# A change to a kernel

A Trainium2 kernel in raw Bass for eight cores. Each change is traced through the code before it is run; then its result is given, and at the end why.

## The inputs

From the reference program:

~~~python
D_MODEL = 2048
BATCH = 4
SEQ = 2048
DEPTH = 1
DEC_BATCH = 128
DEC_SEQ = 8
PAST_LEN = 16384
PAGE_SIZE = 128
N_META = 16
CONV_W = 3
D_CONV = D_MODEL // 2
GLA_HEADS = 4
GLA_DK = (D_MODEL // 2) // GLA_HEADS
GLA_DV = D_MODEL // GLA_HEADS
GATE_RANK = 16
GATE_TAU = 16.0
GLA_CHUNK = 16
D_FF = 5632
EPS = 1e-6
SPLIT_SIZES = (D_CONV, D_CONV, D_CONV,
               GLA_HEADS * GLA_DK, GLA_HEADS * GLA_DK,
               GLA_HEADS * GLA_DV, GLA_HEADS * GLA_DV,
               GATE_RANK, D_MODEL, D_MODEL)
IN_COLS = sum(SPLIT_SIZES)
SPLIT_POINTS = tuple(int(p) for p in np.cumsum(SPLIT_SIZES)[:-1])
kernel_name = "hybrid_conv_gla_convffn_step"
def setup_inputs(seed: int = 0) -> dict:
    key = jax.random.key(seed)
    ks = jax.random.split(key, 24)
    nrm = jax.random.normal
    f32 = jnp.float32
    return {
        "x_prompt": nrm(ks[0], (BATCH, SEQ, D_MODEL), f32),
        "x_sample": nrm(ks[1], (DEC_BATCH, DEC_SEQ, D_MODEL), f32),
        "state_conv": nrm(ks[2], (DEPTH, DEC_BATCH, CONV_W - 1, D_CONV), f32) * 0.5,
        "state_gla": nrm(ks[3], (DEPTH, DEC_BATCH, GLA_HEADS, GLA_DK, GLA_DV), f32) * 0.05,
        "state_ffn_conv": nrm(ks[4], (DEPTH, DEC_BATCH, CONV_W - 1, D_FF), f32),
        "meta_tokens": nrm(ks[5], (N_META, D_MODEL), f32),
        "norm_mix_g": 1.0 + 0.02 * nrm(ks[6], (DEPTH, D_MODEL), f32),
        "w_in": nrm(ks[7], (DEPTH, D_MODEL, IN_COLS), f32) * D_MODEL ** -0.5,
        "conv_mix_w": nrm(ks[8], (DEPTH, CONV_W, D_CONV), f32) * CONV_W ** -0.5,
        "w_conv_out": nrm(ks[9], (DEPTH, D_CONV, D_MODEL), f32) * D_CONV ** -0.5,
        "w_gate_up": nrm(ks[10], (DEPTH, GATE_RANK, GLA_HEADS * GLA_DK), f32) * GATE_RANK ** -0.5,
        "b_gate": 0.1 * nrm(ks[11], (DEPTH, GLA_HEADS * GLA_DK), f32),
        "gla_norm_g": 1.0 + 0.02 * nrm(ks[12], (DEPTH, GLA_DV), f32),
        "w_gla_out": nrm(ks[13], (DEPTH, GLA_HEADS * GLA_DV, D_MODEL), f32) * (GLA_HEADS * GLA_DV) ** -0.5,
        "w_o": nrm(ks[14], (DEPTH, D_MODEL, D_MODEL), f32) * D_MODEL ** -0.5,
        "norm_ffn_g": 1.0 + 0.02 * nrm(ks[15], (DEPTH, D_MODEL), f32),
        "w_ffn_up": nrm(ks[16], (DEPTH, D_MODEL, 2 * D_FF), f32) * D_MODEL ** -0.5,
        "ffn_conv_w": nrm(ks[17], (DEPTH, CONV_W, D_FF), f32) * CONV_W ** -0.5,
        "ffn_conv_b": 0.02 * nrm(ks[18], (DEPTH, D_FF), f32),
        "w_ffn_down": nrm(ks[19], (DEPTH, D_FF, D_MODEL), f32) * D_FF ** -0.5,
        "final_norm_g": 1.0 + 0.02 * nrm(ks[20], (D_MODEL,), f32),
    }
~~~

## The kernel

This version passes the check below. Parts that the changes do not touch are left out, as marked.

~~~python
import contextlib
import numpy as np
import concourse.bass as bass
import concourse.mybir as mybir
from concourse.bass_utils import run_bass_kernel_spmd
F32 = mybir.dt.float32
BF16 = mybir.dt.bfloat16
AF = mybir.ActivationFunctionType
ALU = mybir.AluOpType
AX = mybir.AxisListType
D = 2048
KC = 16
DFF = 5632
FC = 44
DCV = 1024
LEAD = 16
NPO = LEAD + 1024
NS = 128
T = NPO + NS
TP = 1024
EPS = 1e-6
H0 = 14
TH = T - H0
NT_ALL = [(0, 390), (390, 389), (779, 389)]
# ... lines 25 to 27 left out
NT_PRE = [(0, 512), (512, 512)]
CH_OWN = [(0, LEAD)] + [(LEAD + i * 128, 128) for i in range(8)]
CH_PRE = [(i * 128, 128) for i in range(8)]
SAMPLE = (NPO, NS)
TILES_OWN = CH_OWN + [SAMPLE]
OUT_TILES = [(LEAD + i * 128, 128) for i in range(9)]
NSLOT = 4
SLOT = 4096
NCOL = 34
FPARTS = [12, 12, 12, 8]
NAS = 14
SR_G, SR_V, SR_C, SR_A = 0.34, 0.34, 0.30, 0.30
O_CB, O_CC, O_CH, O_Q, O_K, O_V, O_G, O_ALR, O_GA, O_GB = 0, 1024, 2048, 3072, 4096, 5120, 7168, 9216, 9232, 11280
C_GMIX, C_GFFN, C_GGLA, C_CW, C_FW, C_FB = 0, 16, 32, 36, 60, 192
NCST = 236
NOSYNC_SAME = ("pe",)
class _Op:
    __slots__ = ("eng", "fn", "deps", "sig", "sigcnt", "lane", "lanecnt", "is_dma", "ph")
    def __init__(self, eng, fn, is_dma=False, lane=None):
        self.eng = eng
        self.fn = fn
        self.deps = []
        self.sig = False
        self.sigcnt = 0
        self.lane = lane
        self.lanecnt = 0
        self.is_dma = is_dma
class Prog:
    ENGS = ("pe", "act", "dve", "pool", "sp")
    COMPUTE = ("pe", "act", "dve", "pool")
    def __init__(self, nc):
        self.nc = nc
        self.ops = {e: [] for e in self.ENGS}
        self.last_w = {}
        self.readers = {}
        self.lane_cnt = {}
        self.lane_last = {}
        self.rng = {}
        self.over = {}
        self.phase = "init"
        self.scopes = False
    def reg(self, key, lo, hi):
        old = self.rng.get(key)
        if old == (lo, hi):
            return
        assert old is None, key
        self.rng[key] = (lo, hi)
        mine = []
        for k, (a, b) in self.rng.items():
            if k != key and a < hi and lo < b:
                mine.append(k)
                self.over[k].append(key)
        self.over[key] = mine
    def _track(self, o, reads, writes):
        o.ph = self.phase
        deps = {}
        def add(d):
            if d is not None and d is not o:
                deps[id(d)] = d
        for r in reads:
# ... lines 88 to 90 left out
        for w in writes:
# ... lines 92 to 94 left out
            for k in self.over.get(w, ()):
# ... lines 96 to 98 left out
                a, b = self.rng[k]
                if self.rng[w][0] <= a and b <= self.rng[w][1]:
                    self.last_w.pop(k, None)
                    self.readers.pop(k, None)
# ... lines 103 to 109 left out
    def op(self, eng, fn, reads=(), writes=()):
        o = _Op(eng, fn)
        self._track(o, reads, writes)
        self.ops[eng].append(o)
        return o
    def dma(self, eng, fn, lane, reads=(), writes=()):
        o = _Op(eng, fn, is_dma=True, lane=lane)
        self.lane_cnt[lane] = self.lane_cnt.get(lane, 0) + 1
        o.lanecnt = self.lane_cnt[lane]
        self.lane_last[lane] = o
        self._track(o, reads, writes)
        self.ops[eng].append(o)
        return o
    def barrier(self):
        lasts = []
        for e in self.ENGS:
            for o in reversed(self.ops[e]):
                if not o.is_dma and o.fn is not None:
                    lasts.append(o)
                    break
# ... lines 130 to 137 left out
    def emit(self):
        nc = self.nc
        for e in self.ENGS:
            for o in self.ops[e]:
                for d in o.deps:
                    if d.is_dma:
                        continue
                    if d.eng == o.eng and not o.is_dma and d.eng in NOSYNC_SAME:
                        continue
                    d.sig = True
# ... lines 148 to 154 left out
        with contextlib.ExitStack() as st:
            sem_e = {e: st.enter_context(nc.semaphore("s_" + e)) for e in self.COMPUTE}
            sem_l = {l: st.enter_context(nc.semaphore("l%d" % i)) for i, l in enumerate(lanes)}
            block = st.enter_context(nc.Block())
            handles = {"pe": block.tensor, "act": block.scalar, "dve": block.vector,
                       "pool": block.gpsimd, "sp": block.sync}
            def make(e):
                ops = self.ops[e]
                def body(eng):
                    known = {}
                    cur = [None, None]
                    for o in ops:
                        if self.scopes and o.ph != cur[0]:
                            if cur[0] is not None:
                                nc.leave_named_scope(cur[0], cur[1], False)
                            cur[0] = o.ph
                            cur[1] = nc.enter_named_scope(o.ph, False)[0]
                        need = {}
                        for d in o.deps:
                            if d.is_dma:
                                k, v = ("l", d.lane), 16 * d.lanecnt
                            else:
                                if d.eng == e and not o.is_dma and e in NOSYNC_SAME:
                                    continue
                                if not d.sig:
                                    continue
                                k, v = ("e", d.eng), d.sigcnt
# ... lines 182 to 191 left out
                        if o.is_dma:
                            ins.then_inc(sem_l[o.lane], 16)
                        elif o.sig:
                            ins.then_inc(sem_e[e], 1)
                    if e == "sp":
                        for l in lanes:
                            eng.wait_ge(sem_l[l], 16 * self.lane_cnt[l])
                    if self.scopes and cur[0] is not None:
                        nc.leave_named_scope(cur[0], cur[1], False)
                return body
            for e in self.ENGS:
                handles[e](make(e))
def fparts():
    out, c = [], 0
    for n in FPARTS:
        out.append((c, n))
        c += n
    return out
def ffn_order():
    parts = fparts()
    seq = []
    for p, (c0, n) in enumerate(parts):
        for q in range(n // 2):
            if p and q == 1:
                seq.append(("down", p - 1))
            seq.append(("up", p, c0 // 2 + q))
    seq.append(("down", len(parts) - 1))
    return seq
def weight_plan():
# ... lines 221 to 252 left out
def ring_slots(pl):
    out, pos = [], 0
    for (_, _, kcn, _, ncol) in pl:
        need = -(-kcn * ncol // SLOT)
        if pos % NSLOT + need > NSLOT:
            pos += NSLOT - pos % NSLOT
        out.append([(pos + q) % NSLOT for q in range(need)])
        pos += need
    return out
def plan_offsets(pl):
    offs, o = [], 0
    for (_, _, kcn, _, ncol) in pl:
        offs.append(o)
        o += 128 * kcn * ncol
    return offs, o
def build_nc(scopes=False):
# ... lines 269 to 271 left out
    def din(name, shape):
        return nc.dram_tensor(name, shape, F32, kind="ExternalInput").ap()
    def dout(name, shape):
        return nc.dram_tensor(name, shape, F32, kind="ExternalOutput").ap()
    xo = din("xo", [T, D])
    xp = din("xp", [TP, D])
    wflat = din("wflat", [nw])
    wg_d = din("wg", [16, 1024])
    bg_d = din("bg", [128, 8])
    walr_d = din("walr", [128, 256])
# ... lines 282 to 297 left out
    P = Prog(nc)
    P.scopes = scopes
    es = contextlib.ExitStack()
    def sb(name, shape, dt=F32):
        return es.enter_context(nc.sbuf_tensor("sb_sb_" + name, shape, dt))
    def mm(out, lhsT, rhs, start, stop, r, w):
        P.op("pe", lambda e: e.matmul(out, lhsT=lhsT, rhs=rhs, start=start, stop=stop), reads=r, writes=w)
    def tr(out, in_, ident, r, w):
        P.op("pe", lambda e: e.transpose(out, in_, ident), reads=r, writes=w)
    def act(out, in_, func, r, w, bias=None, scale=None, accum=None):
        kw = {}
        if bias is not None:
            kw["bias"] = bias
        if scale is not None:
            kw["scale"] = scale
        if accum is not None:
            kw["accum_out"] = accum
        P.op("act", lambda e: e.activation(out=out, in_=in_, func=func, **kw), reads=r, writes=w)
    def tt(out, in0, in1, op, r, w, eng="dve"):
        P.op(eng, lambda e: e.tensor_tensor(out=out, in0=in0, in1=in1, op=op), reads=r, writes=w)
    def ts(out, in0, s1, op0, r, w, s2=None, op1=None, eng="dve"):
        if op1 is None:
            P.op(eng, lambda e: e.tensor_scalar(out=out, in0=in0, scalar1=s1, scalar2=None, op0=op0), reads=r, writes=w)
        else:
            P.op(eng, lambda e: e.tensor_scalar(out=out, in0=in0, scalar1=s1, scalar2=s2, op0=op0, op1=op1),
                 reads=r, writes=w)
    def stt(out, in0, scalar, in1, op0, op1, r, w):
        P.op("dve", lambda e: e.scalar_tensor_tensor(out=out, in0=in0, scalar=scalar, in1=in1, op0=op0, op1=op1),
             reads=r, writes=w)
    def cp(out, in_, r, w, eng="dve"):
        P.op(eng, lambda e: e.tensor_copy(out=out, in_=in_), reads=r, writes=w)
    def memset(ap, val, w, eng="pool"):
        P.op(eng, lambda e: e.memset(ap, val), writes=w)
    ulane = {"n": 0}
    def dma(out, in_, lane, r=(), w=(), eng="sp"):
        if lane is None:
            ulane["n"] += 1
            lane = ("u", ulane["n"])
        P.dma(eng, lambda e: e.dma_start(out=out, in_=in_), lane=lane, reads=r, writes=w)
    ps = es.enter_context(nc.psum_tensor("ps", [128, 8, 512], F32))
# ... lines 338 to 351 left out
    PSB = lambda b: ("ps", b)
    arena_start = (nc.sbuf_base + 63) // 64 * 64
    ARF = nc.sbuf_top - arena_start - 128
    es.enter_context(nc.sbuf_tensor("sb_fence", [128, ARF // 4], F32))
    AR = (ARF - NSLOT * SLOT * 2) // 64 * 64
# ... lines 357 to 360 left out
    def AT(name, shape, dt, off, key=None, keys=None):
        nbytes = int(np.prod(shape[1:])) * (4 if dt == F32 else 2)
        assert off % 32 == 0 and off + nbytes <= AR, (name, off, nbytes, AR)
        cnt["n"] += 1
        if key is not None:
            P.reg(key, off, off + nbytes)
        if keys is not None:
            step = nbytes // len(keys)
            for i_, k_ in enumerate(keys):
                P.reg(k_, off + i_ * step, off + (i_ + 1) * step)
        return nc.alloc_sbuf_tensor_at("a%d_%s" % (cnt["n"], name), shape, dt, offset=arena_start + off)
    class Bump:
        def __init__(self, off, limit=None):
            self.off = off
            self.limit = limit
        def __call__(self, name, shape, dt=F32, key=None, keys=None):
            nbytes = int(np.prod(shape[1:])) * (4 if dt == F32 else 2)
            o = (self.off + 63) // 64 * 64
            self.off = o + nbytes
            if self.limit is not None:
                assert self.off <= self.limit, (name, self.off, self.limit)
            return AT(name, shape, dt, o, key, keys)
    BIGB = 16 * T * 2
    R0, R1, R2 = 0, BIGB, 2 * BIGB
    HB = 4 * TH * 2
    O_MT = [R1 + (HB * (h_ + 1) + 31) // 32 * 32 for h_ in range(4)]
    O_AB = (O_MT[3] + 8192 + 63) // 64 * 64
    SMPB = 31616
    O_SMP = (AR - SMPB) // 64 * 64
# ... lines 390 to 393 left out
    NTK = ["nT"] + [("nT", i_) for i_ in range(10)]
# ... lines 395 to 397 left out
    A = tA("Ao", [128, 2, T], F32, keys=[("A", 0), ("A", 1)])
    B = tA("Bo", [128, 2, T], F32, keys=[("B", 0), ("B", 1)])
    W6 = tA("W6", [96, 1024], BF16, key="W6")
    O_A6 = (tA.off + 63) // 64 * 64
    A6 = tA("A6", [96, T], BF16)
    wg = tA("wg", [16, 1024], F32, key="wg")
    O_VS = tA.off - 4096
    rm = tA("rmo", [128, T], BF16, key="rm")
    O_LATE = tA.off
    tL = Bump(O_LATE, O_SMP)
    KE = tL("KE", [128, 2, T], BF16, keys=[("KE", 0), ("KE", 1)])
    QE = tL("QE", [128, 2, T], BF16, key="QEall")
    U = tL("U", [128, 2, 512], F32, keys=[("U", 0), ("U", 1)])
# ... lines 411 to 417 left out
    QX = [tS("QX%d" % i, [128, 2, 248], BF16, key=("QX", i)) for i in range(2)]
    KX = [tS("KX%d" % i, [128, 128], BF16, key=("KX", i)) for i in range(2)]
# ... lines 420 to 431 left out
    O_KDT = O_LATE + 8 * D * 2
    KDt = AT("KDt", [128, 8, 1024], BF16, O_KDT, keys=[("KDt", 0), ("KDt", 1)])
    O_X0 = O_KDT + 16384
    O_PU = O_AB + D * 4
# ... lines 436 to 442 left out
    alrp = AT("alrp", [16, TP], F32, R0, keys=[("alrp", 0), ("alrp", 1)])
    wsp = [AT("wsp%d" % i, [16, 1024], BF16, O_X0 + D * 4 + 2048 * i, key=("wsp", i)) for i in range(2)]
    alr = AT("alro", [16, T], F32, O_PU, key="alr")
    osp = [AT("osp%d" % i, [16, T], BF16, O_PU + 4 * T + 2 * T * i) for i in range(2)]
# ... lines 447 to 450 left out
    assert 8 * T <= 4 * T * 4 - D * 4
    def split3(v, kv, hi, khi, lo, klo, c0, c1):
        act(hi[0:16, c0:c1], v[0:16, c0:c1], AF.Copy, [kv], [khi])
        tt(v[0:16, c0:c1], v[0:16, c0:c1], hi[0:16, c0:c1], ALU.subtract, [kv, khi], [kv])
        cp(lo[0][0:16, c0:c1], v[0:16, c0:c1], [kv], [klo[0]])
        tt(v[0:16, c0:c1], v[0:16, c0:c1], lo[0][0:16, c0:c1], ALU.subtract, [kv, klo[0]], [kv])
        cp(lo[1][0:16, c0:c1], v[0:16, c0:c1], [kv], [klo[1]])
    def spread(dst, kd, lo, klo, order, c0, c1):
        for i_, q_ in enumerate(order):
            s_, k_ = (dst, kd) if q_ == 0 else (lo[q_ - 1], klo[q_ - 1])
            dma(dst[16 * (i_ + 1):16 * (i_ + 2), c0:c1], s_[0:16, c0:c1], None, r=[k_], w=[(kd, i_)])
    W6K = ["W6"] + [("W6", i_) for i_ in range(5)]
    def A6K(i):
        return [("A6", i)] + [(("A6", i), i_) for i_ in range(5)]
    def nTk(i):
        t0, tn = NT_ALL[i]
        return ["nT"] + [("nT", k_) for k_, (a_, n_) in enumerate(TILES_OWN) if a_ < t0 + tn and t0 < a_ + n_]
    xbo = [O_X0, O_AB, O_KDT, O_KDT + 8192, R1]
    xb = [AT("xb%d" % i, [128, D], F32, o, key=("xb", i)) for i, o in enumerate(xbo)]
# ... lines 470 to 473 left out
    def load_x(i):
        if i < len(xsrc):
            src, t0, n = xsrc[i]
            dma(xb[xbuf[i]][0:n, :], src[t0:t0 + n, :], ("x", i), w=[("xb", xbuf[i])])
# ... lines 478 to 480 left out
    load_x(1)
    dma(wg[0:16, :], wg_d[0:16, :], None, w=["wg"])
    dma(bg[:], bg_d, None, w=["bg"])
    for i_ in range(2, 5):
# ... lines 485 to 489 left out
    cp(identb[:], identf[:], ["identf"], ["identb"])
    memset(ones[:], 1.0, ["ones"], eng="dve")
    rslots = ring_slots(pl)
    wstate = {"next_dma": 0, "next_use": 0, "released": 0}
# ... lines 494 to 501 left out
            holder[q] = i
        src = wflat[offs[i]:offs[i] + 128 * n].rearrange("(p n) -> p n", p=128)
        for c0 in range(0, n, 2048):
            c1 = min(n, c0 + 2048)
            dma(ring[:, s * SLOT + c0:s * SLOT + c1], src[:, c0:c1], ("w", s), r=[("xb", 2 + i)] if i < 2 else [],
                w=[("ring", s + c0 // SLOT)], eng="pool")
    def prefetch():
        wstate["released"] = wstate["next_use"]
        while wstate["next_dma"] < len(pl):
            if any(holder.get(q, -1) >= wstate["released"] for q in rslots[wstate["next_dma"]]):
                break
            issue_block_dma()
    def view_block(i):
        (_, _, kcn, _, ncol) = pl[i]
        s = rslots[i][0]
        v = ring[:, s * SLOT:s * SLOT + kcn * ncol].rearrange("p (k n) -> p k n", k=kcn)
        return v, [("ring", q) for q in rslots[i]]
    def next_block():
        i = wstate["next_use"]
        if wstate["next_dma"] <= i:
            prefetch()
        wstate["next_use"] += 1
        assert wstate["next_dma"] > i
        return view_block(i)
    prefetch()
    rot3 = {"b": 0}
    def dbank():
        rot3["b"] = (rot3["b"] + 1) % 3
        return rot3["b"]
    BP, BO, BT, BS = (3, 4), 5, 6, 7
    def grp(bank, M, N, lhs, rhs, kcn, reads):
        for kc in range(kcn):
            mm(ps[0:M, bank, 0:N], lhs(kc), rhs(kc), kc == 0, kc == kcn - 1, reads, [PSB(bank)])
    def grp4(bank, M, N, lhs, rhs, reads):
        for kc in range(KC):
            j = kc % 4
            mm(ps[32 * j:32 * j + M, bank, 0:N], lhs(kc), rhs(kc), kc < 4, kc >= KC - 4, reads, [PSB(bank)])
    def sum4(bank, M, N, tmp, ktmp, out, kout):
        cp(tmp, ps[0:M, bank, 0:N], [PSB(bank)], ktmp)
        for j in range(1, 4):
            o_, k_ = (out, kout) if j == 3 else (tmp, ktmp)
            tt(o_, tmp, ps[32 * j:32 * j + M, bank, 0:N], ALU.add, ktmp + [PSB(bank)], k_)
    def cgrp(blk, rk, j, src, skeys, t0, tn, kcn=16):
        bank = dbank()
        grp(bank, 128, tn, lambda kc: blk[:, kc, j * 128:(j + 1) * 128], lambda kc: src[:, kc, t0:t0 + tn],
            kcn, rk + skeys)
        return bank
    def norm1(i, xn, kn):
        src, t0, n = xsrc[i]
        kx, x = ("xb", xbuf[i]), xb[xbuf[i]]
        act(xn[0:n], x[0:n, :], AF.Square, [kx], [kn, ("st1", i)], accum=st1[0:n, i, 0:1])
        act(st1[0:n, i, 1:2], st1[0:n, i, 0:1], AF.Ln, [("st1", i)], [("st1a", i)], scale=1.0 / D, bias=EPS)
        act(st1[0:n, i, 2:3], st1[0:n, i, 1:2], AF.Exp, [("st1a", i)], [("st1b", i)], scale=-0.5)
        ts(xn[0:n], x[0:n, :], st1[0:n, i, 2:3], ALU.mult, [kx, ("st1b", i)], [kn])
    def norm2h(xn, kn, n, dst, dkeys, half):
        bank = 6 + half
        for k8 in range(8):
            kc = half * 8 + k8
            tr(psb[:, bank, k8 * 128:k8 * 128 + n], xn[0:n, kc * 128:(kc + 1) * 128],
               identb[0:n, 0:n], [kn, "identb"], [PSB(bank)])
        gview = cst[:, C_GMIX + half * 8:C_GMIX + half * 8 + 8].unsqueeze(2).to_broadcast([128, 8, n])
        pview = psb[:, bank, 0:1024].rearrange("p (k t) -> p k t", k=8)[:, :, 0:n]
        tt(dst(half), pview, gview, ALU.mult, [PSB(bank), "cst"], dkeys)
    def pre1(i):
        norm1(i, xnp[:, i, :], ("xnp", i))
        load_x({0: 5, 1: 6, 4: 7, 5: 8, 6: 9}.get(i, 99))
    def pre2(i, half):
        hf, q = i // 4, i % 4
        norm2h(xnp[:, i, :], ("xnp", i), 128,
               lambda half: npT[:, hf, half * 8:half * 8 + 8, q * 128:(q + 1) * 128], [("npT", hf)], half)
    def own1(i):
        norm1(8 + i, xno[i % 2][:, :], ("xno", i % 2))
        load_x(8 + i + 2)
    def own2(i, half):
        t0, n = TILES_OWN[i]
        norm2h(xno[i % 2][:, :], ("xno", i % 2), n,
               lambda half: nT[:, half * 8:half * 8 + 8, t0:t0 + n], [("nT", i)], half)
    def alr_pre(hf):
        bank = dbank()
        grp4(bank, 16, 512, lambda kc: alrw[:, kc, :], lambda kc: npT[:, hf, kc, :], ["alrw", ("npT", hf)])
        al_ = alrp[0:16, hf * 512:(hf + 1) * 512]
        sum4(bank, 16, 512, al_, [("alrp", hf)], al_, [("alrp", hf)])
    units = [(hf, h, dk) for hf in range(2) for h in range(4) for dk in range(2)]
    def logit_pre(u):
        hf, h, dk = units[u]
        b, c = u % 3, 2 * h + dk
        a, bb = Apre[b], Bpre[b]
        lb = (3, 5)[u % 2]
        mm(ps[:, lb, :], wg[0:16, c * 128:(c + 1) * 128], alrp[0:16, hf * 512:(hf + 1) * 512], True, True,
           ["wg", ("alrp", hf)], [PSB(lb)])
        if hf == 0:
            memset(a[:, 0:1], 0.0, [("Ap", b)], eng="dve")
        else:
            cp(a[:, 0:1], carry[:, c:c + 1], [("carry", c)], [("Ap", b)])
        act(a[:, 1:513], ps[:, lb, :], AF.Exp, [PSB(lb), "bg"], [("Ap", b)], scale=-1.0, bias=bg[:, c:c + 1])
        act(a[:, 1:513], a[:, 1:513], AF.Ln, [("Ap", b)], [("Ap", b)], bias=1.0)
        P.op("dve", lambda e: e.tensor_tensor_scan(
            out=bb[:, 0:513], data0=ones[:], data1=a[:, 0:513], initial=0.0, op0=ALU.mult, op1=ALU.add),
            reads=[("Ap", b), "ones"], writes=[("Bp", b)])
        if hf == 0:
            cp(carry[:, c:c + 1], bb[:, 512:513], [("Bp", b)], [("carry", c)])
    def decay_pre(u):
        b = u % 3
        a, bb = Apre[b], Bpre[b]
        act(a[:, 0:512], bb[:, 0:512], AF.Exp, [("Bp", b)], [("Ap", b)], scale=-1.0 / 16)
    def kd_tr(u):
        hf, h, dk = units[u]
        b, c = u % 2, 2 * h + dk
        for q in range(4):
            tr(psb[:, 4, q * 128:(q + 1) * 128], KDp[b][:, q * 128:(q + 1) * 128], identb[:, :],
               [("KDp", b), "identb"], [PSB(4)])
        act(KDt[:, hf * 4:hf * 4 + 4, c * 128:(c + 1) * 128], psb[:, 4, 0:512].rearrange("p (q k) -> p q k", q=4),
            AF.Copy, [PSB(4)], [("KDt", hf)])
    pre1(0)
    for i_ in range(4):
        pre2(i_, 0)
        if i_ < 3:
            pre1(i_ + 1)
        pre2(i_, 1)
    ts(bg[:], bg[:], -1.0, ALU.mult, ["bg"], ["bg"])
    alr_pre(0)
    logit_pre(0)
    logit_pre(1)
    decay_pre(0)
    aux = {0: [lambda: pre1(4), lambda: pre1(5), lambda: pre2(4, 0)], 1: [lambda: pre2(4, 1)],
           2: [lambda: pre1(6), lambda: pre2(5, 0)], 3: [lambda: pre2(5, 1), lambda: pre1(7)],
           4: [lambda: pre2(6, 0)], 5: [lambda: pre2(6, 1), lambda: pre2(7, 0)],
           6: [lambda: pre2(7, 1)], 13: [lambda: own1(0)], 15: [lambda: own1(1)]}
    for u, (hf, h, dk) in enumerate(units):
        if u == 7:
            alr_pre(1)
        if u + 2 < len(units):
            if u not in (6, 7):
                logit_pre(u + 2)
            if u == 7:
                logit_pre(8)
                logit_pre(9)
        kblk, kk = view_block(h)
        bank = dbank()
        grp(bank, 128, 512, lambda kc: kblk[:, kc, dk * 128:(dk + 1) * 128], lambda kc: npT[:, hf, kc, :], 16,
            kk + [("npT", hf)])
        if u + 1 < len(units):
            decay_pre(u + 1)
        if u > 0:
            kd_tr(u - 1)
        tt(KDp[u % 2][:, :], ps[:, bank, :], Apre[u % 3][:, 0:512], ALU.mult, [PSB(bank), ("Ap", u % 3)], [("KDp", u % 2)])
        if hf == 1 and dk == 1:
            wstate["next_use"] = h + 1
            prefetch()
        for f_ in aux.get(u, []):
            f_()
    kd_tr(len(units) - 1)
    P.phase = "P2"
    def rm_init():
        memset(rm[:], 1.0, ["rm"], eng="dve")
        memset(rm[:, 0:1], 0.0, ["rm"], eng="dve")
        memset(rm[:, LEAD:NPO:128], 0.0, ["rm"], eng="dve")
        memset(rm[:, NPO:T:8], 0.0, ["rm"], eng="dve")
    def gate_steps(h):
        out = []
        def lg(dk, i):
            def f():
                t0, tn = NT_ALL[i]
                bank = dbank()
                c = 2 * h + dk
                mm(ps[:, bank, 0:tn], W6[0:96, c * 128:(c + 1) * 128], A6[0:96, t0:t0 + tn], True, True,
                   W6K + A6K(i), [PSB(bank)])
                act(A[:, dk, t0:t0 + tn], ps[:, bank, 0:tn], AF.Exp, [PSB(bank), "bg"], [("A", dk)],
                    scale=-1.0, bias=bg[:, c:c + 1])
            return f
        def s1(dk):
            def f():
                act(A[:, dk, :], A[:, dk, :], AF.Ln, [("A", dk)], [("A", dk)], bias=1.0)
                P.op("dve", lambda e: e.tensor_tensor_scan(
                    out=B[:, dk, :], data0=rm[:], data1=A[:, dk, :], initial=0.0, op0=ALU.mult, op1=ALU.add),
                    reads=[("A", dk), "rm"], writes=[("B", dk)])
            return f
        def s2(dk):
            def f():
                act(A[:, dk, :], B[:, dk, :], AF.Exp, [("B", dk)], [("A", dk)], scale=1.0 / 16)
                act(B[:, dk, :], B[:, dk, :], AF.Exp, [("B", dk)], [("B", dk)], scale=-1.0 / 16)
                cp(dl[h % 2][:, dk, 0:1], B[:, dk, LEAD - 1:LEAD], [("B", dk)], [("dl", h % 2)])
                cp(dl[h % 2][:, dk, 1:9], B[:, dk, LEAD + 127:NPO:128], [("B", dk)], [("dl", h % 2)])
                cp(dls[h % 3][:, dk, :], B[:, dk, NPO + 7:T:8], [("B", dk)], [("dls", h % 3)])
            return f
        for dk in range(2):
            out += [lg(dk, 0), lg(dk, 1)]
        for dk in range(2):
            out += [lg(dk, 2), s1(dk)]
        out += [s2(0), s2(1)]
        return out
    def alr_own(i):
        t0, tn = NT_ALL[i]
        bank = dbank()
        grp4(bank, 16, tn, lambda kc: alrw[:, kc, :], lambda kc: nT[:, kc, t0:t0 + tn], ["alrw"] + nTk(i))
        al_ = alr[0:16, t0:t0 + tn]
        sum4(bank, 16, tn, al_, ["alr"], al_, ["alr"])
        split3(alr, "alr", A6, ("A6", i), osp, [("osp", 0, i), ("osp", 1, i)], t0, t0 + tn)
        spread(A6, ("A6", i), osp, [("osp", 0, i), ("osp", 1, i)], [1, 2, 0, 1, 0], t0, t0 + tn)
    msteps = []
    for i_ in range(10):
        msteps.append([lambda i=i_: own2(i, 0)])
        msteps.append([lambda i=i_: own2(i, 1)] + ([lambda i=i_: own1(i + 2)] if i_ + 2 < 10 else []))
    base_ = len(msteps)
    msteps[8].append(rm_init)
    for i_, k_ in ((2, 10), (1, 7), (0, 4)):
        msteps.insert(base_ - 20 + 2 * k_, [lambda i=i_: alr_own(i)])
    def w_split():
        split3(wg, "wg", W6, "W6", wsp, [("wsp", 0), ("wsp", 1)], 0, 1024)
        spread(W6, "W6", wsp, [("wsp", 0), ("wsp", 1)], [0, 0, 1, 1, 2], 0, 1024)
    msteps[base_ - 11].append(w_split)
    msteps += [[f_] for f_ in gate_steps(0)]
    for _r in range(2):
        for f_ in msteps.pop(0):
            f_()
    for m in range(32):
        dc, kh = m // 2, m % 2
        bank = dbank()
        grp(bank, 128, 512, lambda tl: xnp[:, tl, dc * 128:(dc + 1) * 128], lambda tl: KDt[:, tl, kh * 512:(kh + 1) * 512],
            8, [("xnp", t_) for t_ in range(8)] + [("KDt", 0), ("KDt", 1)])
        for q in range(2):
            h = 2 * kh + q
            gm = cst[:, C_GMIX + dc:C_GMIX + dc + 1]
            if kh == 0:
                act(Mt[h][:, dc, :], ps[:, bank, q * 256:(q + 1) * 256], AF.Copy, [PSB(bank), "cst"], [("Mt", h)], scale=gm)
            else:
                ts(Mt[h][:, dc, :], ps[:, bank, q * 256:(q + 1) * 256], gm, ALU.mult, [PSB(bank), "cst"], [("Mt", h)])
        for _r in range(2 if len(msteps) > 32 - m else 1):
            if msteps:
                for f_ in msteps.pop(0):
                    f_()
    while msteps:
        for f_ in msteps.pop(0):
            f_()
    P.phase = "P3"
    dma(gnb[:], gnb_d, None, w=["gnb"])
    sv_ = seqmt[:, :].rearrange("p (g j r) -> p g j r", g=2, j=2)
    tt(seqpt[:, :].rearrange("p (g r) -> p g r", g=2), sv_[:, :, 0, :], sv_[:, :, 1, :], ALU.add, ["seqmt"], ["seqpt"])
    for i_ in range(2):
        memset(QX[i_][:], 0.0, [("QX", i_)], eng="dve")
    def ep_a(n, obank, b):
        act(ogs[b][0:n, :], ps[0:n, obank, :], AF.Square, [PSB(obank)], [("og", b), ("ost", b)], accum=ost[0:n, b, 0:1])
        act(ost[0:n, b, 1:2], ost[0:n, b, 0:1], AF.Ln, [("ost", b)], [("ost1", b)], scale=1.0 / 512, bias=EPS)
        act(ost[0:n, b, 2:3], ost[0:n, b, 1:2], AF.Exp, [("ost1", b)], [("ost2", b)], scale=-0.5)
    def ep_og(n, obank, b):
        stt(ogs[b][0:n, :], ps[0:n, obank, :], ost[0:n, b, 2:3], gnb[0:n, :], ALU.mult, ALU.mult,
            [PSB(obank), ("ost2", b), "gnb"], [("og", b)])
    def ep_b(h, t0, n, b):
        for c in range(4):
            tr(psb[:, BT, c * 128:c * 128 + n], ogs[b][0:n, c * 128:(c + 1) * 128], identb[0:n, 0:n],
               [("og", b), "identb"], [PSB(BT)])
        f = max(0, H0 - t0)
        pview = psb[:, BT, 0:512].rearrange("p (c t) -> p c t", c=4)[:, :, f:n]
        ov = ogT[:, 4 * h:4 * h + 4, t0 + f - H0:t0 + n - H0]
        tt(ov, pview, ov, ALU.mult, [PSB(BT), ("ogT", h)], [("ogT", h)])
    smp = {"n": 0, "ready": 0, "loaded": 0, "ep": None}
    def smp_ep(force=False):
        if smp["ep"] is None:
            return
        h, k = smp["ep"]
        if k > 0 and not force:
            smp["ep"] = (h, k - 1)
            return
        ep_b(h, NPO, 128, 1)
        smp["ep"] = None
    def smp_pair(n):
        i = n % 16
        p_, dk = i // 2, i % 2
        g, r = p_ // 4, p_ % 4
        return n // 16, i, p_, dk, 2 * g, r, [8 * g + r, 8 * g + 4 + r]
    def smp_load(n):
        if n < 64 and n == smp["loaded"]:
            h, i, p_, dk, q0, r, ss = smp_pair(n)
            dma(S0[n % 3][:, :, :], sgla[ss[0]:ss[1] + 1:4, h, dk].rearrange("j p n -> p j n"), ("s0", n % 3),
                w=[("S0", n % 3)])
            smp["loaded"] = n + 1
    def smp_prep(n):
        h, i, p_, dk, q0, r, ss = smp_pair(n)
        st, b = h % 3, n % 2
        cp(QX[b][:, :, 120:128],
           QEs[st][:, dk, :].rearrange("p (q t) -> p q t", q=4)[:, q0:q0 + 2, 8 * r:8 * r + 8],
           [("QEs", st)], [("QX", b)])
        ts(KX[b][:, :], kTs[st][:, dk * 128:(dk + 1) * 128], seqpt[:, p_:p_ + 1], ALU.mult,
           [("kTs", st), "seqpt"], [("KX", b)])
        act(S0b[b][:, :, :], S0[n % 3][:, :, :], AF.Copy, [("S0", n % 3)], [("S0b", b)])
    def smp_step():
        n = smp["n"]
        if n >= 64 or smp["ready"] <= n // 16:
            return False
        h, s, p_, dk, q0, r, ss = smp_pair(n)
        st, b = h % 3, n % 2
        if s == 0:
            smp_load(n)
            smp_load(n + 1)
            smp_prep(n)
        for j in range(2):
            t0 = 32 * (q0 + j)
            mm(ps[:, BP[j], :], KX[b][t0:t0 + 32, :], vts[st][t0:t0 + 32, :], True, True,
               [("KX", b), ("vts", st)], [PSB(BP[j])])
        for j in range(2):
            t0 = 32 * (q0 + j)
            mm(ps[t0:t0 + 32, BS, :], QX[b][:, j, 120 - 8 * r:152 - 8 * r], S0b[b][:, j, :], r == 0 and dk == 0, False,
               [("QX", b), ("S0b", b)], [PSB(BS)])
        if s == 15:
            mm(ps[:, BS, :], atts[st][:, :], vts[st][:, :], False, True, [("atts", st), ("vts", st)], [PSB(BS)])
        if s < 15:
            smp_prep(n + 1)
        for j in range(2):
            stt(S0[n % 3][:, j, :], S0[n % 3][:, j, :], dls[st][:, dk, ss[j]:ss[j] + 1], ps[:, BP[j], :],
                ALU.mult, ALU.add, [("S0", n % 3), ("dls", st), PSB(BP[j])], [("S0", n % 3)])
        dma(o_glas[ss[0]:ss[1] + 1:4, h, dk].rearrange("j p n -> p j n"), S0[n % 3][:, :, :], ("so", n % 3),
            r=[("S0", n % 3)])
        smp_load(n + 2)
        if s == 15:
            ep_a(128, BS, 1)
            ep_og(128, BS, 1)
            smp["ep"] = (h, 3)
        smp["n"] = n + 1
        return True
    acc = {"v": 0.0}
    def smp_tick(rate):
        smp_ep()
        acc["v"] += rate
        while acc["v"] >= 1.0:
            acc["v"] -= 1.0
            smp_step()
    def qkeys(t0, n):
        return [("QE", i) for i, (a_, b_) in enumerate(NT_ALL) if a_ < t0 + n and t0 < a_ + b_] + ["QEall"]
    def chain_step(h, ci):
        nch = len(CH_OWN)
        if ci < nch:
            t0, n = CH_OWN[ci]
            for dk in range(2):
                mm(ps[:, BP[dk], :], kT[0:n, ci, dk * 128:(dk + 1) * 128], vt[0:n, ci, :], True, True,
                   [("kT", ci), ("vt", ci)], [PSB(BP[dk])])
            if ci >= 1:
                ep_b(h, CH_OWN[ci - 1][0], CH_OWN[ci - 1][1], 0)
            mm(ps[0:n, BO, :], attma[0:n, ci, 0:n], vt[0:n, ci, :], True, False, [("attm", ci), ("vt", ci)], [PSB(BO)])
            for dk in range(2):
                mm(ps[0:n, BO, :], QE[:, dk, t0:t0 + n], Sbf[:, dk, :], False, dk == 1,
                   qkeys(t0, n) + [("Sbf", dk)], [PSB(BO)])
            for dk in range(2):
                sc = 1.0 if ci == 0 else dl[h % 2][:, dk, ci - 1:ci]
                stt(U[:, dk, :], U[:, dk, :], sc, ps[:, BP[dk], :], ALU.mult, ALU.add,
# ... lines 846 to 852 left out
            if ci == nch - 1:
                dma(o_glap[h].rearrange("d p n -> p d n"), U[:, :, :], "gp", r=[("U", 0), ("U", 1)])
        elif ci == nch:
            ep_b(h, CH_OWN[ci - 1][0], CH_OWN[ci - 1][1], 0)
    NCHS = len(CH_OWN) + 1
    def prep_steps(h):
        st = h % 3
        def trs(tiles):
            def f():
                for q, ti in enumerate(tiles):
                    t0, n = CH_OWN[ti]
                    for dk in range(2):
                        tr(psb[0:n, BT, q * 256 + dk * 128:q * 256 + (dk + 1) * 128], KE[:, dk, t0:t0 + n], identb[:, :],
                           [("KE", dk), "identb"], [PSB(BT)])
                n = CH_OWN[tiles[0]][1]
                act(kT[0:n, tiles[0]:tiles[-1] + 1, :],
                    psb[0:n, BT, 0:256 * len(tiles)].rearrange("p (q k) -> p q k", q=len(tiles)),
                    AF.Copy, [PSB(BT)], [("kT", t_) for t_ in tiles])
            return f
        def sc(tiles):
            def f():
                for q, ti in enumerate(tiles):
                    t0, n = CH_OWN[ti]
                    for dk in range(2):
                        mm(ps[0:n, BT, q * 128:q * 128 + n], KE[:, dk, t0:t0 + n], QE[:, dk, t0:t0 + n], dk == 0, dk == 1,
                           [("KE", dk)] + qkeys(t0, n), [PSB(BT)])
                n = CH_OWN[tiles[0]][1]
                m_ = len(tiles)
                tt(attma[0:n, tiles[0]:tiles[-1] + 1, 0:n],
                   ps[0:n, BT, :].rearrange("p (q t) -> p q t", q=4)[:, 0:m_, 0:n],
                   maskp[0:n, 0:n].unsqueeze(1).to_broadcast([n, m_, n]), ALU.mult,
                   [PSB(BT), "maskp"], [("attm", t_) for t_ in tiles])
            return f
        def smp_kd():
            cp(QEs[st][:, :, :], QE[:, :, NPO:T], qkeys(NPO, NS), [("QEs", st)])
            for dk in range(2):
                tt(kds[:, dk, :].rearrange("p (s t) -> p s t", s=16),
                   KE[:, dk, NPO:T].rearrange("p (s t) -> p s t", s=16),
                   dls[st][:, dk, :].unsqueeze(2).to_broadcast([128, 16, 8]), ALU.mult,
                   [("KE", dk), ("dls", st)], ["kds"])
        def smp_tr():
            for dk in range(2):
                tr(psb[:, BT, dk * 128:(dk + 1) * 128], kds[:, dk, :], identb[:, :], ["kds", "identb"], [PSB(BT)])
            act(kTs[st][:, :], psb[:, BT, 0:256], AF.Copy, [PSB(BT)], [("kTs", st)])
        def smp_sc():
            for dk in range(2):
                mm(ps[:, BT, 0:128], KE[:, dk, NPO:T], QE[:, dk, NPO:T], dk == 0, dk == 1,
                   [("KE", dk)] + qkeys(NPO, NS), [PSB(BT)])
            tt(atts[st][:, :], ps[:, BT, 0:128], masks[:, :], ALU.mult, [PSB(BT), "masks"], [("atts", st)])
        return [smp_kd, trs([1, 2, 3, 4]), sc([1, 2, 3, 4]), trs([5, 6, 7, 8]), sc([5, 6, 7, 8]), trs([0]), sc([0]),
                smp_tr, smp_sc]
    def G_groups(h):
        def f(blk, rk, j, c, i):
            t0, tn = NT14[i]
            bank = cgrp(blk, rk, j, nT, NTK, t0, tn)
            act(ogT[:, 4 * h + c, t0 - H0:t0 - H0 + tn], ps[:, bank, 0:tn], AF.Silu, [PSB(bank)], [("ogT", h)])
        for g2 in range(2):
            blk, rk = next_block()
            for j in range(2):
                for i in range(3):
                    f(blk, rk, j, 2 * g2 + j, i)
                    yield
            prefetch()
    def K_groups(h):
        blk, rk = next_block()
        for dk in range(2):
            for i, (t0, tn) in enumerate(NT_ALL):
                bank = cgrp(blk, rk, dk, nT, NTK, t0, tn)
                tt(KE[:, dk, t0:t0 + tn], ps[:, bank, 0:tn], A[:, dk, t0:t0 + tn], ALU.mult,
                   [PSB(bank), ("A", dk)], [("KE", dk)])
                yield
        prefetch()
    def Q_groups(h):
        blk, rk = next_block()
        for i, (t0, tn) in enumerate(NT_ALL):
            for dk in range(2):
                bank = cgrp(blk, rk, dk, nT, NTK, t0, tn)
                stt(QE[:, dk, t0:t0 + tn], ps[:, bank, 0:tn], 1.0 / 16, B[:, dk, t0:t0 + tn], ALU.mult, ALU.mult,
                    [PSB(bank), ("B", dk)], [("QE", i)])
                yield
        prefetch()
# ... lines 934 to 957 left out
    for h in range(4):
# ... lines 959 to 963 left out
        for gen in (K_groups(h), Q_groups(h)):
            for _ in gen:
                if h > 0 and ci < NCHS:
                    chain_step(h - 1, ci)
                    ci += 1
# ... lines 969 to 971 left out
        if h < 3:
            gs_ = gate_steps(h + 1)
            mix = []
            while todo or gs_:
                if gs_:
                    mix.append(gs_.pop(0))
# ... lines 978 to 981 left out
        for _ in V_groups(h):
            for _r in range(2 if len(todo) > 11 - k_ else 1):
                if todo:
                    todo.pop(0)()
# ... lines 986 to 997 left out
    LU = NPO - H0
# ... lines 999 to 1005 left out
    MB = 16 * TH * 2
    O5 = R2 + MB
    O_CB = (O5 + 4 * TH * 2 + 4 * 64 + 63) // 64 * 64
    cbuc = AT("cbuc", [128, 8, TH], BF16, O_CB, keys=[("cbuc", c) for c in range(8)])
    CBK = [("cbuc", c) for c in range(8)]
    assert O_CB + 8 * TH * 2 <= O_SMP, (O_CB, O_SMP)
    dma(stl[:, :], sconv, None, w=["stl"])
    def conv3(dst, src, LP, wcol, key_src, key_dst):
        regs = [(src[:, 0:LP + 2], dst[:, 0:LP], LP, None),
                (src[:, LP + 2:LP + 162].rearrange("p (s t) -> p s t", s=16),
                 dst[:, LP:LP + NS].rearrange("p (s t) -> p s t", s=16), 8, 16)]
        for (sv, dv, L, ns) in regs:
            def sl(k):
                return sv[:, k:k + L] if ns is None else sv[:, :, k:k + L]
            ts(dv, sl(0), cst[:, wcol:wcol + 1], ALU.mult, [key_src, "cst"], [key_dst])
            stt(dv, sl(1), cst[:, wcol + 1:wcol + 2], dv, ALU.mult, ALU.add, [key_src, "cst", key_dst], [key_dst])
            stt(dv, sl(2), cst[:, wcol + 2:wcol + 3], dv, ALU.mult, ALU.add, [key_src, "cst", key_dst], [key_dst])
    tick4 = {"ci": 0}
    def tick(r):
        if tick4["ci"] < NCHS:
            chain_step(3, tick4["ci"])
            tick4["ci"] += 1
        else:
            smp_tick(r)
    for c2 in range(4):
# ... lines 1031 to 1043 left out
        for j in range(2):
# ... lines 1045 to 1047 left out
            for i, (t0, tn) in enumerate(NT12):
                bank = cgrp(blk, rk, j, nT, NTK, t0, tn)
                pn = min(tn, NPO - t0)
                tt(ue[j][:, t0 - 12:t0 - 12 + pn], ps[:, bank, 0:pn], ccs[j][:, t0 - 12:t0 - 12 + pn], ALU.mult,
                   [PSB(bank), ("ccs", j)], [("ue", j)])
                if pn < tn:
                    tt(ues[:, :, 2:10], ps[:, bank, pn:tn].rearrange("p (s t) -> p s t", s=16),
                       ccs[j][:, NPO - 12:T - 12].rearrange("p (s t) -> p s t", s=16), ALU.mult,
                       [PSB(bank), ("ccs", j)], [("ue", j)])
                tick(SR_C)
# ... lines 1058 to 1071 left out
    NTH = [(t0 - H0, tn) for (t0, tn) in NT14]
    for c in range(8):
        bank = dbank()
# ... lines 1075 to 1081 left out
    O_CT = (t5.off + 63) // 64 * 64
# ... lines 1083 to 1105 left out
    ZSZ = D * 4
    ZOFF = [R1, R1 + ZSZ, 55872, 55872 + ZSZ]
    O_Z4 = (O_CT + 4 * TH + 63) // 64 * 64
    ZOFF += [O_Z4 + ZSZ * i for i in range(5)]
    O_XN = O_Z4 + 5 * ZSZ
    z = [AT("z%d" % i, [128, D], F32, o, key=("z", i)) for i, o in enumerate(ZOFF)]
    def load_z(i):
        t0, n = OUT_TILES[i]
        dma(z[i][:, :], xo[t0:t0 + n, :], ("z", i), w=[("z", i)])
# ... lines 1115 to 1139 left out
    for i in range(4):
        load_z(i)
    dma(xh[:, :], xo[H0:LEAD, :], None, w=["xh"])
    TILES6 = [(2, xh, "xh", 0)] + [(128, z[i], ("z", i), 2 + 128 * i) for i in range(9)]
    rot = {"b": 0}
    def bank_of(nb):
        b = rot["b"] % nb
        rot["b"] += 1
        return b
    def norm6_a(k):
        n, zt, kz, i0 = TILES6[k]
        b = k % 2
        kst = ("st6", k)
        P.op("dve", lambda e: e.tensor_reduce(out=st6[0:n, k, 4:5], in_=st6[0:n, k, 0:4], op=ALU.add, axis=AX.X),
             reads=[kst], writes=[("st6b", k)])
        act(st6[0:n, k, 5:6], st6[0:n, k, 4:5], AF.Ln, [("st6b", k)], [("st6c", k)], scale=1.0 / D, bias=EPS)
        act(st6[0:n, k, 6:7], st6[0:n, k, 5:6], AF.Exp, [("st6c", k)], [("st6d", k)], scale=-0.5)
        act(xn[b][0:n, :], zt[0:n, :], AF.Copy, [kz, ("st6d", k)], [("xn", b)], scale=st6[0:n, k, 6:7])
# ... lines 1158 to 1190 left out
    O_ACT = R2
    actb = AT("actb", [128, NAS, 1152], BF16, O_ACT, keys=[("actb", i) for i in range(NAS)])
    O_F = O_ACT + NAS * 1152 * 2
# ... lines 1194 to 1198 left out
    LG = 1024
# ... lines 1200 to 1207 left out
    GCT = [(0, 383), (383, 768), (768, 1152)]
    for q, (a_, b_) in enumerate(GCT):
        P.reg(("gc", q), o_ + a_ * 4, o_ + b_ * 4)
    NP = max(FPARTS)
# ... lines 1212 to 1217 left out
    def load_spg(p):
        if p < len(parts):
            c0, n = parts[p]
            dma(spg[p % 2][:, 0:n, :], sffn[:, c0:c0 + n, :], ("spg", p % 2), w=[("spg", p % 2)])
    NTA = [(t0 - H0, tn) for (t0, tn) in NT16]
    def group(bank, blk, rk, j, kcn, kc_src, src, src_keys, t0, tn):
        for kc in range(kcn):
            mm(ps[:, bank, 0:tn], blk[:, kc, j * 128:(j + 1) * 128], src[:, kc, t0:t0 + tn],
               kc == 0, kc == kcn - 1, rk + src_keys, [PSB(bank)])
    def n2k(t0, tn):
        return ["n2T"] + [("n2T", k) for k, (n, _, _, i0) in enumerate(TILES6) if i0 < t0 + tn and t0 < i0 + n]
    def a_grp(blk, rk, j, i, nb=8):
        t0, tn = NTA[i]
        bank = bank_of(nb)
        group(bank, blk, rk, j, 16, None, n2T, n2k(t0, tn), t0, tn)
        act(a_sb[j][:, i * 384:i * 384 + tn], ps[:, bank, 0:tn], AF.Copy, [PSB(bank)], [("a_sb", j)])
    def up(p, c2, first=False):
# ... lines 1235 to 1261 left out
                def sl(k):
                    return sv[:, :, k:k + L] if smp_ else sv[:, k:k + L]
# ... lines 1264 to 1266 left out
        def silu_t(j, c, i):
            a_, b_ = GCT[i]
            act(gc[:, a_:b_], gc[:, a_:b_], AF.Silu, [("gc", i), "cst"], [("gc", i)], bias=cst[:, C_FB + c:C_FB + c + 1])
            tt(actb[:, c % NAS, a_:b_], gc[:, a_:b_], a_sb[j][:, a_:b_], ALU.mult,
               [("gc", i), ("a_sb", j)], [("actb", c % NAS)])
        prev = None
        for j in range(2):
# ... lines 1274 to 1277 left out
            for i, (t0, tn) in enumerate(NTH):
# ... lines 1279 to 1285 left out
                conv_t(j, c, i)
                if prev is not None:
                    silu_t(*prev)
                prev = (j, c, i)
# ... lines 1290 to 1296 left out
    def down_k(blk, rk, p, ti, bank, k0, k1):
        c0, n = parts[p]
        for kc in range(k0, k1):
            s = (c0 + kc) % NAS
            mm(ps[:, bank, :], actb[:, s, ti * 128:(ti + 1) * 128], blk[:, kc, :],
               kc == 0, kc == n - 1, rk + [("actb", s)], [PSB(bank)])
    def down_mm(blk, rk, p, ti, g, last, bank=None):
# ... lines 1304 to 1309 left out
        zs = z[ti][:, g * 512:(g + 1) * 512]
        if not last:
            tt(zs, zs, ps[:, bank, :], ALU.add, [("z", ti), PSB(bank)], [("z", ti)])
            return
        tt(zs, zs, ps[:, bank, :], ALU.add, [("z", ti), PSB(bank)], [("zb", ti, g)])
        act(junk[:, :], zs, AF.Square, [("zb", ti, g)], ["junk", ("st8", ti)], accum=st8[:, ti, g:g + 1])
    def final_a(ti):
        P.op("dve", lambda e: e.tensor_reduce(out=st8[:, ti, 4:5], in_=st8[:, ti, 0:4], op=ALU.add, axis=AX.X),
             reads=[("st8", ti)], writes=[("st8b", ti)])
        act(st8[:, ti, 5:6], st8[:, ti, 4:5], AF.Ln, [("st8b", ti)], [("st8c", ti)], scale=1.0 / D, bias=EPS)
        act(st8[:, ti, 6:7], st8[:, ti, 5:6], AF.Exp, [("st8c", ti)], [("st8d", ti)], scale=-0.5)
    def final_b(ti, halves=(0, 1)):
        for hf in halves:
            zs = z[ti][:, hf * 1024:(hf + 1) * 1024]
            stt(zs, zs, st8[:, ti, 6:7], gfin[:, hf * 1024:(hf + 1) * 1024], ALU.mult, ALU.mult,
                [("zb", ti, 2 * hf), ("zb", ti, 2 * hf + 1), ("st8d", ti), "gfin"], [("zf", ti, hf)])
            dma(y[ti * 128:(ti + 1) * 128, hf * 1024:(hf + 1) * 1024], zs, None, r=[("zf", ti, hf)])
    load_spg(0)
    load_spg(1)
    for item in ffn_order():
# ... lines 1330 to 1332 left out
        p = item[1]
        if p < len(parts) - 1:
            for g in range(4):
                blk, rk = next_block()
# ... lines 1337 to 1339 left out
        else:
            dma(gfin[:, :], gfin_d, None, w=["gfin"])
            for g in range(1):
# ... lines 1343 to 1348 left out
                for ti in range(9):
                    down_mm(blk, rk, p, ti, g, True, held[ti] if ti < len(held) else None)
                prefetch()
            rest = [next_block() for _ in range(3)]
            for ti in range(9):
                for g in range(1, 4):
                    down_mm(rest[g - 1][0], rest[g - 1][1], p, ti, g, True)
                    if g == 1 and ti >= 1:
                        final_a(ti - 1)
                if ti >= 1:
# ... lines 1359 to 1365 left out
_NC_CACHE = {}
def _layout_block(Wm, kc0, kcn, col0, ncol):
    sub = Wm[kc0 * 128:(kc0 + kcn) * 128, col0:col0 + ncol]
    return np.ascontiguousarray(sub.reshape(kcn, 128, ncol).transpose(1, 0, 2)).reshape(128, kcn * ncol)
def kernel(x_prompt, x_sample, state_conv, state_gla, state_ffn_conv, meta_tokens,
# ... lines 1371 to 1374 left out
    A_ = lambda a: np.asarray(a, dtype=f32)
# ... lines 1376 to 1381 left out
    for (name, kc0, kcn, col0, ncol), o in zip(pl, offs):
        wflat[o:o + 128 * kcn * ncol] = _layout_block(mats[name], kc0, kcn, col0, ncol).reshape(-1)
    wg = np.ascontiguousarray(A_(w_gate_up)[0])
    walr = _layout_block(mats["w_in"], 0, 16, O_ALR, 16)
    def pp(v, nch):
        return np.ascontiguousarray(A_(v).reshape(nch, 128).T)
# ... lines 1388 to 1408 left out
    for c in range(8):
# ... lines 1410 to 1412 left out
        xp_c = hp_pad[base:base + TP][::-1]
        own = hp_pad[base + TP:base + TP + NPO]
        xo_c = np.concatenate([own, x_sample[16 * c:16 * c + 16].reshape(NS, D)], axis=0)
        in_maps.append({
            "xo": np.ascontiguousarray(xo_c), "xp": np.ascontiguousarray(xp_c), "wflat": wflat,
            "wg": wg, "sgla": np.ascontiguousarray(A_(state_gla)[0, 16 * c:16 * c + 16].reshape(16, 4, 2, 128, 512)),
            "sconv": np.ascontiguousarray(A_(state_conv)[0, 16 * c:16 * c + 16].reshape(32, DCV)),
            "sffn": np.ascontiguousarray(A_(state_ffn_conv)[0, 16 * c:16 * c + 16].reshape(32, FC, 128).transpose(2, 1, 0)),
# ... lines 1421 to 1423 left out
    if _NC_CACHE.get("prep_only"):
        return in_maps
    if "nc" not in _NC_CACHE:
        _NC_CACHE["nc"] = build_nc()
    res = run_bass_kernel_spmd(_NC_CACHE["nc"], in_maps, core_ids=list(range(8))).results
# ... lines 1429 to 1451 left out
~~~

## The check

Each version is built for the chip and then run in the instruction-level simulator with its race detector on. The run must end, and the outputs must be finite and agree with the reference within bounds. A version can fail by a data race, a semaphore race, a deadlock, NaN or inf, wrong values, a read of memory that it has not written, or a refusal by the build. The simulator fills memory that was never written with NaN and refuses most reads of bytes that still belong to an earlier tile.

## Change 1, to the kernel above

~~~diff
--- before.py
+++ after.py
@@ -619,27 +619,36 @@
             pre1(i_ + 1)
         pre2(i_, 1)
     ts(bg[:], bg[:], -1.0, ALU.mult, ["bg"], ["bg"])
+    def rm_init():
+        memset(rm[:], 1.0, ["rm"], eng="dve")
+        memset(rm[:, 0:1], 0.0, ["rm"], eng="dve")
+        memset(rm[:, LEAD:NPO:128], 0.0, ["rm"], eng="dve")
+        memset(rm[:, NPO:T:8], 0.0, ["rm"], eng="dve")
+    def w_split():
+        split3(wg, "wg", W6, "W6", wsp, [("wsp", 0), ("wsp", 1)], 0, 1024)
+        spread(W6, "W6", wsp, [("wsp", 0), ("wsp", 1)], [0, 0, 1, 1, 2], 0, 1024)
     alr_pre(0)
-    logit_pre(0)
-    logit_pre(1)
-    decay_pre(0)
-    aux = {0: [lambda: pre1(4), lambda: pre1(5), lambda: pre2(4, 0)], 1: [lambda: pre2(4, 1)],
-           2: [lambda: pre1(6), lambda: pre2(5, 0)], 3: [lambda: pre2(5, 1), lambda: pre1(7)],
+    aux = {0: [lambda: pre1(4), lambda: pre1(5)], 1: [lambda: pre2(4, 0)], 2: [lambda: pre2(4, 1), lambda: pre1(6)],
+           3: [lambda: pre2(5, 0), lambda: pre2(5, 1), lambda: pre1(7)],
            4: [lambda: pre2(6, 0)], 5: [lambda: pre2(6, 1), lambda: pre2(7, 0)],
-           6: [lambda: pre2(7, 1)], 13: [lambda: own1(0)], 15: [lambda: own1(1)]}
+           6: [lambda: pre2(7, 1)], 10: [rm_init], 13: [lambda: own1(0)], 15: [lambda: own1(1), w_split]}
     for u, (hf, h, dk) in enumerate(units):
         if u == 7:
             alr_pre(1)
-        if u + 2 < len(units):
-            if u not in (6, 7):
-                logit_pre(u + 2)
-            if u == 7:
-                logit_pre(8)
-                logit_pre(9)
+        if u + 2 < len(units) and u not in (0, 6, 7):
+            logit_pre(u + 2)
         kblk, kk = view_block(h)
         bank = dbank()
         grp(bank, 128, 512, lambda kc: kblk[:, kc, dk * 128:(dk + 1) * 128], lambda kc: npT[:, hf, kc, :], 16,
             kk + [("npT", hf)])
+        if u == 0:
+            logit_pre(0)
+            logit_pre(1)
+            decay_pre(0)
+            logit_pre(2)
+        elif u == 7:
+            logit_pre(8)
+            logit_pre(9)
         if u + 1 < len(units):
             decay_pre(u + 1)
         if u > 0:
@@ -652,11 +661,6 @@
             f_()
     kd_tr(len(units) - 1)
     P.phase = "P2"
-    def rm_init():
-        memset(rm[:], 1.0, ["rm"], eng="dve")
-        memset(rm[:, 0:1], 0.0, ["rm"], eng="dve")
-        memset(rm[:, LEAD:NPO:128], 0.0, ["rm"], eng="dve")
-        memset(rm[:, NPO:T:8], 0.0, ["rm"], eng="dve")
     def gate_steps(h):
         out = []
         def lg(dk, i):
@@ -703,13 +707,8 @@
         msteps.append([lambda i=i_: own2(i, 0)])
         msteps.append([lambda i=i_: own2(i, 1)] + ([lambda i=i_: own1(i + 2)] if i_ + 2 < 10 else []))
     base_ = len(msteps)
-    msteps[8].append(rm_init)
     for i_, k_ in ((2, 10), (1, 7), (0, 4)):
         msteps.insert(base_ - 20 + 2 * k_, [lambda i=i_: alr_own(i)])
-    def w_split():
-        split3(wg, "wg", W6, "W6", wsp, [("wsp", 0), ("wsp", 1)], 0, 1024)
-        spread(W6, "W6", wsp, [("wsp", 0), ("wsp", 1)], [0, 0, 1, 1, 2], 0, 1024)
-    msteps[base_ - 11].append(w_split)
     msteps += [[f_] for f_ in gate_steps(0)]
     for _r in range(2):
         for f_ in msteps.pop(0):
@@ -722,7 +721,7 @@
         for q in range(2):
             h = 2 * kh + q
             gm = cst[:, C_GMIX + dc:C_GMIX + dc + 1]
-            if kh == 0:
+            if kh == 0 or dc % 2:
                 act(Mt[h][:, dc, :], ps[:, bank, q * 256:(q + 1) * 256], AF.Copy, [PSB(bank), "cst"], [("Mt", h)], scale=gm)
             else:
                 ts(Mt[h][:, dc, :], ps[:, bank, q * 256:(q + 1) * 256], gm, ALU.mult, [PSB(bank), "cst"], [("Mt", h)])
~~~

### Trace

1. Hunks in order.
- Hunk 1a: `rm_init` and `w_split` are defined earlier; bodies unchanged.
- Hunk 1b: `logit_pre(0)`, `logit_pre(1)`, `decay_pre(0)`, `logit_pre(2)` move behind the k-group of u=0; `logit_pre(8)`, `logit_pre(9)` behind that of u=7 (banks 3, 5; `Apre`, `Bpre`, `carry`).
- Hunk 1c: `aux` shifts `pre2(4,·)`, `pre2(5,0)` one unit later; `rm_init` runs at u=10 (`rm`), `w_split` at u=15 (`wg`, `W6`, `wsp`).
- Hunks 2, 3: old definitions and `msteps` appends removed.
- Hunk 4: `Mt` evacuation goes to ScalarE also for kh=1, odd dc.

2. Logit and decay order. New u=0: group, logit 0, logit 1, decay 0, logit 2, decay 1, `tt(KDp[0], ..., Apre[0])`. `Apre[0]` is final after decay 0, before the `tt`. Logit 2 uses b=2, bank 3, after logit 0's `act` read of `PSB(3)`, a declared key. u=1: logit 3 overwrites `Apre[0]` after u=0's `tt`. u=5 issues logit 7; u=6 none. u=7: `alr_pre(1)`, group, logit 8 (b=2), logit 9 (b=0), decay 8, `tt` reading `Apre[1]`. Is a live buffer overwritten? `Apre[2]` was consumed at u=5, `Apre[0]` at u=6, so neither is. u=13 issues logit 15, the last reader of `alrp` and the last of `wg` before `w_split`. The k-groups use `dbank` 0 to 2, apart from 3 and 5.

3. `pre1`/`pre2` order. `pre2(4,0)` at u=1 follows `pre1(4)` at u=0; `pre2(5,·)` at u=3 follows `pre1(5)`; `pre1(6)` u=2 precedes `pre2(6,0)` u=4; `pre1(7)` u=3 precedes `pre2(7,0)` u=5. All eight half-tiles of `("npT",1)` are written by u=6, ahead of `alr_pre(1)`. The `pre1` sequence 4, 5, 6, 7 is kept, so `load_x` keeps its order.

4. `msteps` positions. It holds 20 steps, three inserts at 20, 14, 8, and ten gate steps: 33, before and after. The removed appends changed no length, so the pop schedule stands. `w_split` used index 9 after the inserts: `own2(4,0)`, inside the `Mt` loop. `rm_init` sat on the same step. Both now move about eight to fourteen steps earlier.

5. Where `W6`, `wg`, `rm` lie. Let b0 be the start of `tA` (left out). `A`: 2·1168·4 = 9344 bytes, b0..+9344. `B`: +9344..+18688. `W6`: 2048 bytes, +18688..+20736. `A6`: 2336 bytes, to +23072. `wg`: +23104..+27200. `rm`: +27200..+29536 = `O_LATE`. `O_AB`: `HB` = 4·1154·2 = 9232, R1 = 37376, `O_MT[3]` = 37376+36928 = 74304, `O_AB` = 82496. If b0 is `O_AB`, then `xb[1]` is +0..+8192, `O_PU` = +8192, `alr` +8192..+12864, `osp` +12864..+17536, all below `W6`.

6. Is `rm` or `W6` overlaid by prefix buffers still live? The allocations of `xnp`, `npT`, `Apre`, `Bpre`, `KDp`, `xno` are left out. The constants give sizes: `O_KDT = O_LATE + 8 * D * 2` leaves 32768 bytes above `O_LATE`, the size of eight bf16 tiles of D, so above `rm`. The names `O_PU` and the assert `8 * T <= 4 * T * 4 - D * 4` concern the room between +8192 and +18688, inside `A` and `B`. `wg` is live through the whole prefix at +23104, and `rm` lies between it and `O_LATE`. No printed tensor covers +27200..+29536 in the prefix. `W6` at +18688 could be hit by something longer than 10496 bytes starting at `O_PU`; that cannot be settled from the printed lines. At u=15 the still-pending prefix readers are `kd_tr(15)` (`KDp`), `own2(0,·)`, `own2(1,·)` (`xno`), and the `Mt` loop (`xnp`, `KDt`).

7. `rm` content. Four DVE memsets under key `"rm"`; `NOSYNC_SAME = ("pe",)` leaves DVE to DVE dependencies signalled. The first reader is `s1`'s scan with `reads=[("A", dk), "rm"]`, far later. Between, does a printed write cover `rm`? `KE` starts at or above `O_LATE`, `wg` ends at +27200; none does.

8. `w_split` destroys `wg`: `tt(v, v, hi, ALU.subtract, [kv, khi], [kv])`. Its last other reader is the matmul of logit 15 at u=13, with `["wg", ("alrp", hf)]`. Issue at u=15 follows it, and the write under `"wg"` carries the dependency on that reader. `gate_steps` reads `W6`, not `wg`. The values stay as before.

9. `wsp` against `xb[0]`. `xb[0]` is at `O_X0`, 8192 bytes; `wsp[i]` is at `O_X0 + D * 4 + 2048 * i`, just past it. So the own-tile loads through `xb[0]` do not overlap. What else lives at `O_X0`+8192..+12288? A candidate is `xno` or `KDp`, whose offsets are left out. Test for `xno`: in the old position `own2(4,0)` read `xno[0]` while `xno[1]` held tile 5 awaiting `own2(5,·)`, so both were live when `wsp` was written, and neither overlaps `wsp` or `W6`. The same argument clears `xnp`, `KDt`, `Mt`, `nT`, `alr`, `osp`, `A6`, the active `xb`. Left are buffers live at u=15 but dead in the `Mt` loop.

10. Those buffers: `npT`, `Apre`, `Bpre`, `alrp` have their last reads at u=15's group, `tt`, `decay_pre(15)` and logit 15, all issued before `aux[15]`; registered keys order an overwrite behind them. `KDp[1]` is different: written by u=15's `tt`, read by `kd_tr(15)` after the loop, hence after `w_split`. Does `KDp[1]` (1024 bytes) overlap `wsp` or `W6`? The allocation is left out. A `wsp` overlap would change partitions 0 to 15 of `KDp[1]` and give wrong values; three `Apre` and three `Bpre` of at least 2052 bytes total at least 12312, more than the 10496 bytes between `O_PU` and `W6`, so a run from `O_PU` could reach past +18688. With 64-byte padding, six take 6·2112 = 12672, ending at +20864, past `W6` (+20736); `KDp` behind them would sit at +20864..+22912, in `A6`'s range and below `wg` at +23104. On that layout `W6` overlays only `Apre`/`Bpre`, the last of them b=2, used by unit 14 and finished. The fit is suggestive, not printed.

11. `spread` DMAs from SP write `W6[16:96]` under `("W6", i_)`, keys with no registered range. Are they ordered behind older users of those bytes? Each reads `"W6"` or `("wsp", ·)`, written after `act(hi...)` whose write under the registered `"W6"` depends on overlapped keys: `wsp[0]` follows the `tt` reading `khi`. The chain closes through that first activation. Each DMA has its own lane.

12. Hunk 4. dc=1, kh=1: both q go to ScalarE, `AF.Copy` with a `[128,1]` scale from `cst`, PSUM in, SBUF out, which ScalarE may read. Both halves of a bank share one engine, since the condition does not depend on q. `("Mt", h)` for h=2, 3 now alternates DVE and ScalarE writers; write-after-write dependencies point backwards in program order, so no cycle forms. Both compute `ps * gm`.

13. Weighing. No printed line shows a fault. The riskiest new accesses are the early writes of `W6`, `wsp` and `rm` over prefix buffers whose offsets are left out; the `wg` hazard is closed by logit 15's `["wg", ("alrp", hf)]` issuing at u=13 and `split3`'s write key `[kv]`, and the `W6` DMAs by `key="W6"`. An unseen overlap with `KDp[1]` or a prefix buffer under `rm` would give wrong values or a race. The version should pass.

Verdict before the run: it passes the check (chance of passing: 77 in 100).

### Result

The version passed the check.

## Why change 1 passed

A near version failed with a data race:

~~~text
PsumBankConflict: PSUM bank conflict (core 0): DVE READ(ps) and the earlier Activation READ(ps) both use PSUM bank 2, partitions 0-31, and nothing orders them: the earlier instruction is Activation instruction #101 and engine DVE is only synchronized with Activation instructions through #98.
Prior Instruction I-16380 : ACT Activation out=[dt.bfloat16@a6_Mt2_49_set:[[4096, 128], [1, 256]]] in=[dt.float32@ps_set+1024:[[4096, 128], [1, 256]], 0, dt.float32@sb_sb_cst_set:[[236, 128], [1, 1]], 0] func=ActivationFunctionType.Copy  update:S[s_act]++1
[cut]
~~~

From that version to this one:

~~~diff
--- before.py
+++ after.py
@@ -722,5 +722,5 @@
             h = 2 * kh + q
             gm = cst[:, C_GMIX + dc:C_GMIX + dc + 1]
-            if kh == 0 or q == 0:
+            if kh == 0 or dc % 2:
                 act(Mt[h][:, dc, :], ps[:, bank, q * 256:(q + 1) * 256], AF.Copy, [PSB(bank), "cst"], [("Mt", h)], scale=gm)
             else:
~~~

The most fragile place is the `Mt` evacuation. For one m, both q read the same PSUM bank, `ps[:, bank, q * 256:(q + 1) * 256]`, on all 128 partitions, and write separate keys `("Mt", h)`, h = 2·kh + q. With `if kh == 0 or dc % 2:` the engine depends on m alone, so a bank is read by one engine before its next matmul group.

The near version had `q == 0`: at kh=1, q=0 went to ScalarE (`Mt2`) and q=1 to VectorE. Both only read `PSB(bank)` and share no written key. The message reports that pair: an Activation read into `Mt2` from bank 2 (`ps_set+1024` = 2·512), instruction #101, and a DVE read synchronized only through #98. The DVE instruction is not printed; it is likely the `ts` into `Mt[3]`.

The rule comes from the message and agrees with the Trainium skill, "PSUM — Partial Sum Buffer": two engines on one bank and quadrant at once collide, read against read and on disjoint columns included. In the original, `kh == 0` gave the same protection.

As to `wg`, the early `w_split` holds because `logit_pre(15)`, its last reader before the split, issues at u=13, ahead of `split3` at u=15, and the overwrite under `"wg"` carries the dependency on that reader.

The trace in hindsight. The forecast was right. Step 12 held the deciding fact, that the condition does not depend on q, but never named the bank collision, and step 13 ranked other accesses riskier. Step 4's "Both now move about eight to fourteen steps earlier" is false for `rm_init`: index 9 to u=15 is ten steps, but `rm_init` moves to u=10, five units further, about fifteen. Steps 5, 6, 9 and 10 rested on left-out allocations; b0 = `O_AB` and step 10's layout were guesses. Steps 2, 8 and 11 relied on partly left-out `_track`. The pass settles, for the simulator, the doubts on `KDp[1]`, `W6`, `wsp` and `rm`; the chip was not run.

To carry over. When a change rebalances PSUM evacuation between ScalarE and VectorE, list the reads of each bank with their engines. Two engines reading one bank and quadrant, even on disjoint columns, need an explicit order, or the split must be made per bank or per quadrant.
